# A change to a kernel

A Trainium2 kernel in raw Bass. Each change is traced through the code before it is run; then its result is given, and at the end why.

## The inputs

From the reference program:

~~~python
D_MODEL = 1024
BATCH = 1
SEQ = 512
DEPTH = 2
N_MIXERS = 2
N_A_LAYERS = (DEPTH + 1) // 2
N_B_LAYERS = DEPTH // 2
RMS_EPS = 1e-6
NEG_INF = -1e30
A_GROUPS = ((128, 1), (512, 4), (2048, 16))
A_N_GROUPS = len(A_GROUPS)
A_HEADS = 16
A_HEAD_DIM = D_MODEL // A_HEADS
A_WIDTH = A_HEADS * A_HEAD_DIM
A_IN_WIDTH = A_N_GROUPS * 3 * A_WIDTH
ROPE_THETA = 10000.0
B_HEADS = 4
B_KEY_DIM = D_MODEL // 2 // B_HEADS
B_VAL_DIM = D_MODEL // B_HEADS
B_QK_WIDTH = B_HEADS * B_KEY_DIM
B_V_WIDTH = B_HEADS * B_VAL_DIM
B_GATE_RANK = 16
B_GATE_TAU = 16.0
B_CHUNK = 64
B_IN_WIDTH = 2 * B_QK_WIDTH + 2 * B_V_WIDTH + 2 * B_GATE_RANK
FFN_HIDDEN = -(-8 * D_MODEL // (3 * 256)) * 256
MIX_WIDTH = D_MODEL
N_HEADS = 8
QK_NOPE_DIM = 64
QK_ROPE_DIM = 32
V_HEAD_DIM = 64
Q_LORA_RANK = 384
KV_LORA_RANK = 256
ATTN_WIDTH = N_HEADS * V_HEAD_DIM
Q_BLOCK = 128
CONV_WIDTH = MIX_WIDTH - ATTN_WIDTH
CONV_GROUPS = 8
CONV_K = 3
PROJ_WIDTH = sum(PROJ_SPLITS)
D_FF = 2816
N_MOD = 9
def setup_inputs(seed=0):
    out = dict(first_inputs(seed))
    for name, value in second_inputs(seed + 1).items():
        if name != "x":
            out[name + "_2"] = value
    return out
def setup_inputs(seed=0):
    import zlib
    import numpy as np
    out = dict(_drawn_inputs(seed))
    spreads = {}
    factors = {'a_q_norm': 8.0,
     'a_k_norm': 8.0,
     'b_gate_bias_f': 2.941,
     'b_gate_bias_b': 2.733,
     'b_out_norm': 4.473,
     'q_a_norm_2': 4.09,
     'ffn2_norm_2': 3.193,
     'ffn1_norm_2': 3.742,
     'attn_out_norm_2': 2.996,
     'conv_out_norm_2': 2.797}
    for name, (base, spread) in spreads.items():
        noise = np.random.default_rng([zlib.crc32(name.encode()), seed]).standard_normal(out[name].shape)
        drawn = base * np.exp(spread * noise) if base else spread * noise
        out[name] = __import__('jax').numpy.asarray(drawn.astype(out[name].dtype))
    for name, factor in factors.items():
        out[name] = (out[name] * factor).astype(out[name].dtype)
    return out
~~~

## The kernel

This version passes the check below. Parts that the changes do not touch are left out, as marked.

~~~python
from contextlib import ExitStack, contextmanager
import concourse.bass as bass
from concourse import mybir
F32 = mybir.dt.float32
F32R = mybir.dt.float32r
U8 = mybir.dt.uint8
BF16 = mybir.dt.bfloat16
I32 = mybir.dt.int32
ACT = mybir.ActivationFunctionType
ALU = mybir.AluOpType
ds = bass.ds
P = 128
T = 512
D = 1024
KT = D // P
FT = 22
PARTS = ((0, 8), (8, 7), (15, 7))
# ... lines 18 to 20 left out
ADA_COLS = 1536
ADA_M = ADA_COLS // P
ADA_RING = 4
ADA_STEPS = (0, 1, 3, 4)
ADA_TURNS = ((0, 1), (2, 3), (4,), (5,), (6,), (7,), (), ())
# ... lines 26 to 33 left out
MIXER_COLS = [{"q": 3 * P, "kv": 2 * P}.get(kind, D) for kind, _ in MIXER] + [D, D]
# ... lines 35 to 37 left out
    at = 0
# ... lines 39 to 54 left out
        for var, per, _ in self.loops:
# ... lines 56 to 60 left out
    def slot(self, a=0):
        return (self.p + a) % RING
# ... lines 63 to 65 left out
        for var, _, uses in self.loops:
            c = c + var * uses[s]
        return c * 16
    def step(self):
        self.uses[self.slot()] += 1
        self.n += 1
        self.p += 1
# ... lines 73 to 83 left out
    def link(self, ins):
        self.mark(ins)
        self.sync()
@contextmanager
def tile_loop(eng, pos, iters, per, uses=None, chain=None, links=0):
    start, marks, before = pos.n, chain.n if chain else 0, list(pos.uses)
# ... lines 90 to 102 left out
    pos.n = start + per * iters
    pos.uses = [b + u * iters for b, u in zip(before, uses)]
class NormSems:
    def __init__(self, sem, name, kt):
        self.kt = kt
# ... lines 108 to 120 left out
        self.first, self.every, self.set, self.kt = first, every, set, sems.kt
# ... lines 122 to 127 left out
def program(nc, A, out):
    ctx = ExitStack()
    with ctx:
# ... lines 131 to 167 left out
        ones = fixed("ones", [P, 2])
# ... lines 169 to 187 left out
        beside = Region(norm_at, norm_end)
# ... lines 189 to 198 left out
        nmax1 = attn1("nmax1", [P, 8])
        lsum1 = attn1("lsum1", [P, 8])
# ... lines 201 to 207 stand in the diff
        vg = gla("vg", [P, 4, D])
        rg = gla("rg", [P, KT, T])
        zg = gla("zg", [32, T])
# ... lines 211 to 246 left out
        blk2.at = max(blk2.at, ffn1st.at)
        gs = blk2("gs", [P, 2, 3, 8])
        shift = blk2("shift", [P, 2, 3, 8])
        gate = blk2("gate", [P, 2, 3, 8])
# ... lines 251 to 258 left out
        psP = ctx.enter_context(nc.psum_tensor("psP", [P, RING, T], F32))
        psS = ctx.enter_context(nc.psum_tensor("psS", [P, 2, 2 * T], F32))
        psM = ctx.enter_context(nc.psum_tensor("psM", [P, T], F32))
# ... lines 262 to 279 left out
        N_attn, N_ffn0, N_gla, N_ffn1 = (Norm(x_norms, k) for k in range(4))
        N_f1, N_mix, N_f2 = (Norm(x_norms, 4 + k, 3) for k in range(3))
# ... lines 282 to 294 left out
        F0 = Ffn("ffn0", N_ffn0, A["gu1"][0], A["down1"][0], 0)
        F1 = Ffn("ffn1", N_ffn1, A["gu1"][1], A["down1"][1], 1)
        F2 = Ffn("b2ffn1", N_f1, A["gu2"], A["down2"], None)
        F3 = Ffn("b2ffn2", N_f2, A["gu3"], A["down3"], None)
# ... lines 299 to 303 left out
        mix_ready = sem("mix_ready")
# ... lines 305 to 321 left out
        a_split = (lambda kt: a_hi[:, kt, :]), (lambda kt: a_lo[:, kt, :])
# ... lines 323 to 326 left out
        def _(sp):
            pos = TilePos()
            def load(src, cols=D):
                sp.wait_ge(lo_done, pos.free(0))
                sp.dma_start(raw[:, pos.slot(), 0:cols], src).then_inc(landed[pos.slot()], 16)
# ... lines 332 to 345 left out
            def ffn(F, l, after_first=None):
# ... lines 347 to 349 left out
                for n, (f0, nf) in enumerate(PARTS):
# ... lines 351 to 357 left out
                    for j in range(6 * (nf // 3), 2 * nf):
                        load(one(F.gu, l * 2 * FT + 2 * f0 + j))
                    cols = slice(f0 * P, (f0 + nf) * P)
                    if F.ada is None:
                        load_many(lambda m: one(F.down, l * KT + m)[:, cols], KT, nf * P)
                    else:
                        for m in range(KT):
                            load(one(F.down, m)[:, cols], nf * P)
                            for k in ADA_TURNS[m]:
                                ada(first + KT + k, k % ADA_RING)
                    if n == 0 and after_first:
                        after_first()
            sp.dma_start(par[:, :], A["par"]).then_inc(consts_in, 16)
            sp.dma_start(ident[:, :], A["ident"]).then_inc(consts_in, 16)
# ... lines 372 to 415 left out
        def _(act):
            pos = TilePos()
            chain = Chain(act, scalar_chain)
            copy = ACT.Copy
            def hi(a, cols):
                act.wait_ge(landed[pos.slot(a)], pos.landed(a))
                act.wait_ge(tile_done, pos.free(a))
                s = pos.slot(a)
                nc.scalar.activation(w_hi[:, s, 0:cols], raw[:, s, 0:cols], copy).then_inc(hi_done, 1)
            def evac(func=copy, m=P, **kw):
                act.wait_ge(tile_done, pos.count(RING + 1))
                act.wait_ge(y_used, pos.free(0))
                s = pos.slot()
                nc.scalar.activation(ybuf[0:m, s, :], psP[0:m, s, :], func, **kw).then_inc(evac_done, 1)
# ... lines 430 to 439 stand in the diff
                elif gate_col is None:
                    evac()
                else:
                    evac(scale=gate_col(m))
# ... lines 444 to 446 left out
            def norm(N, l, dst, sh=None, only_std=False, only_hi=False):
                if not only_hi:
                    std(N, l)
                if only_std:
                    return
                for m in range(N.kt):
                    act.wait_ge(N.t_ready, N.turns(l) * N.kt + (m + 1))
                    if sh is None:
                        i = nc.scalar.activation(dst(m), tb[:, m % 2, :], copy)
                    else:
                        i = nc.scalar.activation(dst(m), tb[:, m % 2, :], ACT.Identity, bias=sh(m))
                    i.then_inc(N.hi_ready, 1)
            def rotation():
                act.wait_ge(angle_ready, 1)
                nc.scalar.activation(rope2[:, :], ang[:, :], ACT.Sin).then_inc(sin_ready, 1)
            def ffn(l, nxt, gate_col=None, after_second=None):
                for n, (f0, nf) in enumerate(PARTS):
                    if n == 2 and after_second:
# ... lines 465 to 484 stand in the diff
            act.wait_ge(consts_in, 32)
            nc.scalar.activation(spare[:, :], pc("c", 0, 8), copy).then_inc(evac_done, RING)
            hi(0, D)
            hi(1, D)
            norm(N_attn, 0, h_split[0])
            nc.scalar.activation(cact[:, :], pc("c", 0, 8), ACT.Silu).then_inc(cact_ready, 1)
            nc.scalar.preload_act_table_set("natural_log_exp_and_others")
            def attention(t, s):
                def copied(u):
                    act.wait_ge(turned1, s * 8 + (u + 1))
                    nc.scalar.activation(probT1[:, u % 2, :], psS[:, 1, 0:T], copy).then_inc(probT1_ready, 1)
# ... lines 496 to 500 left out
                for i in range(9):
                    if t is not None:
                        y = pos.slot()
                        act.wait_ge(tile_done, pos.count(RING + 1))
# ... lines 505 to 532 left out
                if s is not None:
                    act.wait_ge(pv1_done, s * 4 + 4)
                    act.wait_ge(mix_ready, s + 1)
                    nc.scalar.activation(o1[:, :].rearrange("p (q r) -> p r q", r=4),
                                         psM[:, :].rearrange("p (r q) -> p r q", r=4), copy).then_inc(o1_ready, 1)
# ... lines 538 to 540 left out
            attention(0, None)
            with tile_loop(act, pos, 3, 18) as it:
# ... lines 543 to 552 stand in the diff
                nc.scalar.activation(soft[:, :], logit[:, :], ACT.Abs).then_inc(soft_done, 1)
                act.wait_ge(soft_done, 3 * c + 1)
# ... lines 555 to 557 left out
            def exps(c):
                act.wait_ge(bcum_ready, c + 1)
# ... lines 560 to 575 stand in the diff
            with act.Fori(0, 4) as h:
                for d in range(2):
                    act.wait_ge(ket_done, h * 2 + (d + 1))
                    nc.scalar.activation(ket[:, d, :, :], psS[:, d, 0:T].rearrange("p (b c) -> p b c", c=P), copy)\
                        .then_inc(ket_ready, 1)
                for b in range(4):
                    act.wait_ge(og_done, h * 4 + (b + 1))
                    src = psP[:, 2, 0:256] if b % 2 == 0 else psM[:, 0:256]
# ... lines 584 to 601 stand in the diff
                norm(N_cq, l, cq_split[0], only_hi=True)
                norm(N_ckv, l, ckv_split[0], only_hi=True)
                ahead = iter(MIXER_COLS[2:])
                def next_tile(short=False):
                    if not short:
                        hi(2, next(ahead))
# ... lines 608 to 617 left out
                def turned(h, i):
                    act.wait_ge(turned2, l * 32 + (h * 4 + i + 1))
                    n = (i + 1) * P
                    nc.scalar.activation(probT2[:, 0:n], psS[:, 0, T:T + n], copy).then_inc(probT2_ready, 1)
                def outputs(h):
                    act.wait_ge(pv2_done, l * 32 + (h * 4 + 4))
                    nc.scalar.activation(attn[:, h // 2, :], psM[:, :], copy).then_inc(o2_ready, 1)
# ... lines 625 to 649 left out
                    if h in (0, 2, 4):
                        next_tile()
# ... lines 652 to 660 stand in the diff
            pos = TilePos()
            def slot_ready(a=0):
                pe.wait_ge(lo_done, pos.count(RING + 1 + a))
                pe.wait_ge(evac_done, pos.free(a))
            def highs(rhs, n, kt, s):
                hi, lo = w_hi[:, s, kt * P:kt * P + P], w_lo[:, s, kt * P:kt * P + P]
                nc.tensor.matmul(psP[:, s, :], hi, rhs[0](kt), start=(n == 0), stop=False)
                nc.tensor.matmul(psP[:, s, :], lo, rhs[0](kt), start=False, stop=False)
            def lows(K, rhs, n, kt, s):
                mm = nc.tensor.matmul(psP[:, s, :], w_hi[:, s, kt * P:kt * P + P], rhs[1](kt), start=False, stop=(n == K - 1))
                if n == K - 1:
                    mm.then_inc(tile_done, 1)
            def keep_warm(count):
                for _ in range(count):
                    nc.tensor.matmul(psS[:, 1, 0:320], ident[:, :], par[:, 0:320], start=True, stop=True)
            def tile(K, rhs, before=None, beside=None):
                slot_ready()
                for kt in range(K):
                    if before:
                        before(kt)
                    for work in (beside or {}).get(kt, ()):
                        work()
                    highs(rhs, kt, kt, pos.slot())
                    lows(K, rhs, kt, kt, pos.slot())
                for work in (beside or {}).get(K, ()):
                    work()
                pos.step()
            def tiles(count, K, rhs, before=None):
                if count >= RING:
                    with tile_loop(pe, pos, count // RING, RING):
                        for j in range(RING):
                            tile(K, rhs, before=before if j == 0 else None)
                for j in range(count % RING):
                    tile(K, rhs)
# ... lines 695 to 706 left out
            def token_sums(src, dst):
                for b in range(4):
                    mm = nc.tensor.matmul(dst[:, b:b + 1], src[:, b * P:(b + 1) * P], ones[:, 0:1],
# ... lines 710 to 714 left out
            def spread(N, l, dst):
                pe.wait_ge(N.rstd_ready, N.turns(l) + 1)
                for b in range(4):
# ... lines 718 to 738 stand in the diff
                if a == 0:
                    pe.wait_ge(ada_used, ADA_RING + (g + 1) * KT)
# ... lines 741 to 747 stand in the diff
            def ffn(F, l):
                for n, (f0, nf) in enumerate(PARTS):
                    if n == 0:
                        two_tiles(KT, h_split, h_wait(F.norm, l))
                    tiles(2 * nf - (2 if n == 0 else 0), KT, h_split)
                    def a_wait(kt):
                        if kt == 0 or kt == nf - 1:
                            pe.wait_ge(F.a_ready, l * FT + (f0 + (nf if kt else nf - 1) + 1))
                    if F.ada is None:
                        tiles(KT, nf, a_split, before=a_wait)
# ... lines 758 to 768 stand in the diff
            keep_warm(3)
            for q in range(4):
                pe.wait_ge(x_summed, q + 1)
                mm = token_sums(x_squares[:, 2 * q, :], psM[:, 4 * q:4 * q + 4])
            mm.then_inc(N_attn.stat_ready, 1)
# ... lines 774 to 780 stand in the diff
                        if i > 0:
                            pe.wait_ge(hvar_ready, t * 6 + i)
                        for b in range(4):
                            mm = nc.tensor.matmul(psS[:, 1, 768 + 2 * b:770 + 2 * b], sq1[:, i % 2, b * P:(b + 1) * P],
                                                  headsum[:, :], start=True, stop=True)
                        mm.then_inc(stat1_ready, 1)
                    else:
                        back = -2 if i < 8 else -1
                        pe.wait_ge(evac_done, pos.count(RING + 1 + back))
                        if i == 6:
                            pe.wait_ge(hvar_ready, t * 6 + 6)
                        else:
                            pe.wait_ge(y_used, pos.count(RING + back))
                        for b in range(4):
                            mm = nc.tensor.transpose(psS[:, 1, T + b * P:T + (b + 1) * P],
                                                     ybuf[:, pos.slot(back), b * P:(b + 1) * P], ident[:, :])
                        mm.then_inc(vturn_done, 1)
                def third(i):
# ... lines 799 to 803 left out
                    for b in range(4):
                        mm = nc.tensor.transpose(psS[:, 1, b * P:(b + 1) * P],
                                                 rstd_wide[:, i % 2, 2 * b:2 * b + 2, :].rearrange("p a c -> p (a c)"),
                                                 ident[:, :])
                    mm.then_inc(bc1_ready, 1)
                def scores(r):
# ... lines 810 to 818 left out
                    for j in range(4):
                        a, e = max(0, 64 - P * j), min(256, T + 64 - P * j)
                        for o in (0, 64):
                            mm = nc.tensor.matmul(psS[32 * j:32 * j + 32, 0, 8 * o + a:8 * o + e],
                                                  q1[o:o + 64, s_at, 0, r * P + 32 * j:r * P + 32 * j + 32],
                                                  k1[o:o + 64, s_at, 0, P * j - 64 + a:P * j - 64 + e], start=True, stop=True)
                            if j == 3:
                                mm.then_inc(scores1, 1)
                def turn(u, i):
                    pe.wait_ge(prob1_ready, s * 8 + (u + 1))
                    if u % 2:
                        pe.wait_ge(probT1_ready, s * 8 + u)
                    elif i is not None and i >= 3:
                        pe.wait_ge(qk1_ready, t * 6 + (i - 2))
                    for j in range(4):
                        mm = nc.tensor.transpose(psS[:, 1, j * P:(j + 1) * P], prob1[:, u % 2, j * P:(j + 1) * P], ident[:, :])
                    mm.then_inc(turned1, 1)
                def weigh(r, i):
                    pe.wait_ge(probT1_ready, s * 8 + (2 * r + 2))
                    if r == 0:
                        pe.wait_ge(o1_ready, s + 1)
                        pe.wait_ge(y_used, pos.count(RING - i))
# ... lines 841 to 844 left out
                    for j in range(4):
                        for h, o in heads:
# ... lines 847 to 852 left out
                            nc.tensor.matmul(out_q, v1[:, s_at, 0, j, o:o + 64], p_q, start=False, stop=False)
                    for h, o in heads:
# ... lines 855 to 875 stand in the diff
                    elif s is not None or i > 1:
                        tile(KT, h_split, beside=beside)
                    if i >= 1:
                        second(i - 1)
                    if 2 <= i < 8:
                        third(i - 2)
            attention(0, None, 0, None)
            with tile_loop(pe, pos, 3, 18) as it:
# ... lines 884 to 894 stand in the diff
                    pe.wait_ge(y_used, pos.count(RING - 3))
                for b in range(4):
                    mm = nc.tensor.transpose(psS[:, i % 2, b * P:(b + 1) * P],
                                             ybuf[:, pos.slot(-2), b * P:(b + 1) * P], ident[:, :])
                mm.then_inc(vgturn_done, 1)
            def logits(c):
                if c == 0:
                    pe.wait_ge(gla_in, 48)
                    pe.wait_ge(y_used, pos.count(RING - 2))
# ... lines 904 to 907 left out
            two_tiles(KT, h_split, h_wait(N_gla, 0))
# ... lines 909 to 915 left out
            pe.wait_ge(y_used, pos.count(RING - 8))
            with pe.Fori(0, 4) as h:
                pe.wait_ge(gmix_ready, h * 2 + 1)
                for d in range(2):
                    pe.wait_ge(kq_ready, h * 2 + (d + 1))
                    for b in range(4):
                        c = slice(b * P, (b + 1) * P)
                        mm = nc.tensor.matmul(psP[:, d, c], kd[:, d, c], qd[:, d, c], start=True, stop=True)
                    mm.then_inc(intra_done, 1)
                    for b in range(4):
                        mm = nc.tensor.transpose(psS[:, d, b * P:(b + 1) * P], ke[:, d, b * P:(b + 1) * P], ident[:, :])
                    mm.then_inc(ket_done, 1)
# ... lines 928 to 939 left out
                for b in range(4):
# ... lines 941 to 950 left out
                    for k, (rows, lhs, rhs) in enumerate(steps):
                        mm = nc.tensor.matmul(bank[rows, :], lhs, rhs, start=(k == 0), stop=(k == len(steps) - 1),
                                              skip_group_check=True)
                    mm.then_inc(og_done, 1)
                pe.wait_ge(on_ready, h + 1)
                for e in range(2):
                    for b in range(4):
                        mm = nc.tensor.transpose(psS[:, e, b * P:(b + 1) * P], og[:, b, e * P:(e + 1) * P], ident[:, :])
                    mm.then_inc(ot_done, 1)
            tiles(KT, KT, a_split, before=lambda kt: pe.wait_ge(gmix_ready, 9) if kt == 0 else None)
# ... lines 961 to 967 stand in the diff
                tiles(4, KT, h_split)
# ... lines 969 to 975 left out
                def turn_values():
                    pe.wait_ge(evac_done, pos.count(RING))
                    for b in range(4):
                        mm = nc.tensor.transpose(psS[:, 1, T + b * P:T + (b + 1) * P],
                                                 ybuf[:, pos.slot(-1), b * P:(b + 1) * P], ident[:, :])
                    mm.then_inc(v2turn_done, 1)
                def scores(h, i):
                    if i == 0:
                        pe.wait_ge(qk2_ready, l * 8 + (h + 1))
                    if i >= 2:
                        pe.wait_ge(masked2, l * 32 + (h * 4 + i - 1))
                    n = (i + 1) * P
                    nc.tensor.matmul(psS[:, i % 2, 0:n], q2[0:96, i * P:n], k2[0:96, 0:n], start=True, stop=True)\
                        .then_inc(scores2, 1)
                def turn(h, i):
                    pe.wait_ge(prob2_ready, l * 32 + (h * 4 + i + 1))
                    for j in range(i + 1):
                        mm = nc.tensor.transpose(psS[:, 0, T + j * P:T + (j + 1) * P],
                                                 prob2[:, i % 2, j * P:(j + 1) * P], ident[:, :])
                    mm.then_inc(turned2, 1)
                def weigh(h, i):
                    pe.wait_ge(probT2_ready, l * 32 + (h * 4 + i + 1))
                    if i == 0:
                        pe.wait_ge(y_used, pos.count(RING))
                        if h % 2 == 0 and h > 0:
                            pe.wait_ge(o2_ready, l * 4 + h // 2)
                    o = 64 * (h % 2)
                    for j in range(i + 1):
                        mm = nc.tensor.matmul(psM[o:o + 64, i * P:(i + 1) * P], v2[:, j, :],
                                              probT2[:, j * P:(j + 1) * P], start=(j == 0), stop=(j == i))
                    mm.then_inc(pv2_done, 1)
                for h in range(8):
# ... lines 1008 to 1013 left out
                    tile(3, cq_split, before=h_wait(N_cq, l) if h == 0 else None,
                         beside={1: late(weigh, 1), 2: late(turn, 2), 3: late(weigh, 2)})
# ... lines 1016 to 1046 left out
        def _(dve):
# ... lines 1048 to 1050 left out
            def lo_of(a, cols):
                dve.wait_ge(hi_done, pos.count(a + 1))
                s = pos.slot(a)
                v.tensor_tensor(w_lo[:, s, 0:cols], raw[:, s, 0:cols], w_hi[:, s, 0:cols].bitcast(F32), ALU.subtract)\
                    .then_inc(lo_done, 1)
            def y(m=P):
                dve.wait_ge(evac_done, pos.count(RING + 1))
                return ybuf[0:m, pos.slot(), :]
            def used(ins, n=1, wait=True):
                ins.then_inc(y_used, n)
                pos.step()
                if wait:
                    dve.wait_ge(y_used, pos.count(RING))
            def stand(i):
                v.memset(spare[:, i:i + 1], 0.0)
            def squares(N, m, src, into):
                if m == 0:
                    ins = v.tensor_tensor(into[:, :], src, src, ALU.mult)
                elif m == KT - 1:
                    ins = v.tensor_tensor(sq[:, :], src, src, ALU.mult)
                else:
                    chain.link(v.tensor_tensor(sq[:, :], src, src, ALU.mult))
                    ins = v.tensor_tensor(into[:, :], into[:, :], sq[:, :], ALU.add)
# ... lines 1074 to 1107 left out
            def scaled(N, l, src, g, dst, sh=None, bc=None):
                dve.wait_ge(N.bc_ready, N.turns(l) + 1)
                def rest(m):
                    dve.wait_ge(N.hi_ready, N.turns(l) * N.kt + (m + 1))
                    hi, low = dst[0](m).bitcast(F32), dst[1](m)
# ... lines 1113 to 1127 left out
            def norm(N, l, g, sh=None):
                if N is not N_attn:
                    variance(N, l, D, None, True)
                finish_rstd(N, l)
                scaled(N, l, lambda m: xT[:, m, :], g, h_split, sh)
            def residual(m, N=None, gate_col=None):
                if N is not None and m == KT - 1:
                    used(v.memset(spare[:, 7:8], 0.0), wait=False)
                    dve.wait_ge(tile_done, pos.count(RING))
                    src = psP[:, pos.slot(-1), :]
                    if gate_col is None:
                        i = v.tensor_tensor(xT[:, m, :], xT[:, m, :], src, ALU.add)
                    else:
                        i = v.scalar_tensor_tensor(xT[:, m, :], src, gate_col(m), xT[:, m, :], ALU.mult, ALU.add)
                    i.then_inc(evac_done, 1)
                    dve.wait_ge(evac_done, pos.count(RING))
                    squares(N, m, xT[:, m, :], acc)
                    return
                used(v.tensor_tensor(xT[:, m, :], xT[:, m, :], y(), ALU.add), wait=N is not None)
# ... lines 1147 to 1159 stand in the diff
            def a_at(m):
                if isinstance(m, int):
                    return a_hi[:, m, :], a_lo[:, m, :]
                return (a_hi[:, ds(m, 1), :].rearrange("p a t -> p (a t)"),
                        a_lo[:, ds(m, 1), :].rearrange("p a t -> p (a t)"))
# ... lines 1165 to 1177 left out
            def mods_of(g):
                dve.wait_ge(ada_summed, g + 1)
                c = slice(g * ADA_M, (g + 1) * ADA_M)
                v.tensor_tensor(mods[:, c], psS[:, 0, T:T + ADA_M], pc("b_ada", g * ADA_M, ADA_M), ALU.add)\
                    .then_inc(mods_done, 1)
            def ffn(F, l, N, nxt, after_first=None, gate_col=None):
                def ada(g, kt, it=None):
                    c = g * KT + kt
                    if it is None:
# ... lines 1187 to 1223 stand in the diff
                    if n == 0 and after_first:
                        after_first()
            chain.mark(v.memset(ones[:, :], 1.0))
# ... lines 1227 to 1242 left out
            var, _, _, aux = smalls(0)
# ... lines 1244 to 1247 left out
            v.scalar_tensor_tensor(var, psM[:, 12:16], 1.0 / D, aux, ALU.mult, ALU.add).then_inc(N_attn.var_ready, 1)
# ... lines 1249 to 1256 left out
            def attention(t, s, t_at):
                def sums(i):
                    dve.wait_ge(stat1_ready, t * 6 + (i + 1))
                    v.tensor_scalar(hvar[:, :], psS[:, 1, 768:776], 1.0 / 64, EPS, ALU.mult, ALU.add).then_inc(hvar_ready, 1)
                def widen(i):
                    dve.wait_ge(hrstd_ready, t * 6 + (i + 1))
                    def last(inv, aux):
                        v.scalar_tensor_tensor(rstd_wide[:, i % 2, :, :],
                                               aux.rearrange("p (a o) -> p a o", o=1).broadcast_to((P, 8, 64)), 1.5,
                                               inv.rearrange("p (a o) -> p a o", o=1).broadcast_to((P, 8, 64)),
                                               ALU.add, ALU.mult).then_inc(wide_ready, 1)
# ... lines 1268 to 1332 left out
                if s is not None:
                    dve.wait_ge(o1_ready, s + 2)
                    hi, low = a_at(s)
                    chain.link(v.tensor_copy(hi, o1[:, :]))
                    v.tensor_tensor(low, o1[:, :], hi.bitcast(F32), ALU.subtract).then_inc(mix_ready, 1)
            attention(0, None, 0)
            with tile_loop(dve, pos, 3, 18, chain=chain, links=PAIRS_LINKS) as it:
# ... lines 1340 to 1354 stand in the diff
            for d in range(2):
                i = v.tensor_copy(pick[:, d, :].rearrange("p (b c) -> p b c", c=P),
                                  pairs[:, d, :].rearrange("p (b c) -> p b c", b=1).broadcast_to((P, 4, P)))
                chain.link(i)
# ... lines 1359 to 1364 left out
            def gate_sums(c):
# ... lines 1366 to 1370 left out
                turn = slice(None, None, -1) if c % 2 else slice(None)
                v.tensor_tensor_scan(bcum[:, turn], segment[:, :], logit[:, turn], 0.0, ALU.mult, ALU.add)\
                    .then_inc(bcum_ready, 1)
            def values(i):
# ... lines 1375 to 1387 stand in the diff
                    pos.step()
# ... lines 1389 to 1394 stand in the diff
                chain.loops.append((h, GLA_LINKS))
                v.tensor_copy(vh[:, :, :], vg[:, :, ds(h * 256, 256)]).then_inc(vh_ready, 1)
# ... lines 1397 to 1431 left out
                v.tensor_scalar(var, ssg[:, :], 1.0 / 256, EPS, ALU.mult, ALU.add).then_inc(gvar_ready, 1)
# ... lines 1433 to 1438 left out
                for e in range(2):
# ... lines 1440 to 1445 left out
                    hi, low = a_at(h * 2 + e)
                    chain.link(v.tensor_copy(hi, om))
                    v.tensor_tensor(low, om, hi.bitcast(F32), ALU.subtract).then_inc(gmix_ready, 1)
# ... lines 1449 to 1451 left out
            def layer_consts(l):
                def mod(j):
                    return mods[:, l * 72 + j * 8:l * 72 + j * 8 + 8]
                dve.wait_ge(mods_done, 6 * (l + 1))
                for k, name in enumerate(("ffn1", "mix", "ffn2")):
                    v.scalar_tensor_tensor(gs[:, l, k, :], mod(3 * k + 1), 1.0, lc(l, name, 0, 8), ALU.add, ALU.mult)
                    v.tensor_copy(shift[:, l, k, :], mod(3 * k))
                    i = v.tensor_scalar(gate[:, l, k, :], mod(3 * k + 2), 1.0, 1.0 if k == 1 else 0.5, ALU.add, ALU.mult)
                i.then_inc(lpar_ready, 1)
                dve.wait_ge(lpar_ready, l + 1)
# ... lines 1462 to 1483 stand in the diff
                chain.sync()
                chain.link(v.tensor_tensor(k2[64:96, :], pe2[0:32, :], prod[0:32, :], ALU.add))
# ... lines 1486 to 1490 left out
                ahead = iter(MIXER_COLS[2:])
# ... lines 1492 to 1564 left out
                       (lambda m: a_hi[:, 4 + m, :], lambda m: a_lo[:, 4 + m, :]), bc=psS[:, 1, T:2 * T])
                heads_squares(7)
# ... lines 1567 to 1575 stand in the diff
                v.scalar_tensor_tensor(xT[:, m, :], xT[:, m, :], pc("final_norm", m), psS[:, 0, 0:T], ALU.mult, ALU.mult)\
                    .then_inc(LAST[0].t_ready, 1)
# ... lines 1578 to 1582 left out
def _layout(x):
# ... lines 1584 to 1586 left out
    A = {}
# ... lines 1588 to 1657 left out
def kernel(**inputs):
# ... lines 1659 to 1663 left out
    A = {n: nc.dram_tensor("in_" + n, a.shape, mybir.dt.from_np(a.dtype), kind="ExternalInput").ap()
# ... lines 1665 to 1670 left out
~~~

## The check

Each version is built for the chip and then run in the instruction-level simulator with its race detector on. The run must end, and the outputs must be finite and agree with the reference within bounds. A version can fail by a data race, a semaphore race, a deadlock, NaN or inf, wrong values, a read of memory that it has not written, or a refusal by the build. The simulator fills memory that was never written with NaN and refuses most reads of bytes that still belong to an earlier tile.

## Change 1, to the kernel above

~~~diff
--- before.py
+++ after.py
@@ -201,7 +201,7 @@
         linv1 = attn1("linv1", [P, 8])
         ffn1st = Region(shared_at, SBUF_END)
         adaw = ffn1st("adaw", [P, ADA_RING, ADA_COLS])
-        ada_acc = ffn1st("ada_acc", [P, ADA_COLS])
+        ada_acc = ffn1st("ada_acc", [P, 2, ADA_COLS])
         gla = Region(shared_at + 2 * D * 4, SBUF_END)
         qg = gla("qg", [P, 4, T])
         kg = gla("kg", [P, 4, T])
@@ -430,10 +430,10 @@
                 pos.step()
             def project(gate_col=None):
                 for m in range(KT):
-                    hi(2, D)
                     if m == KT - 2:
                         nc.scalar.activation(warm[:, :], ident[:, 0:1], ACT.Sqrt)
                     residual(m == KT - 1, m, gate_col)
+                    hi(2, D)
             def residual(last, m, gate_col):
                 if last:
                     pos.step()
@@ -465,20 +465,20 @@
                         after_second()
                     with tile_loop(act, pos, nf // 3, 6):
                         for j in range(6):
+                            evac(ACT.Silu if j % 2 == 0 else copy)
                             hi(2, D)
-                            evac(ACT.Silu if j % 2 == 0 else copy)
                     rest = 2 * (nf % 3)
-                    after = (D, D) if n + 1 < len(PARTS) else nxt
+                    after = (D, D, D) if n + 1 < len(PARTS) else nxt
                     shapes = [D] * rest + [nf * P] * KT + list(after)
                     for j in range(rest):
-                        hi(2, shapes[j + 2])
                         evac(ACT.Silu if j % 2 == 0 else copy)
+                        hi(2, shapes[j + 3])
                     if n + 1 == len(PARTS):
                         nc.scalar.activation(warm[:, :], ident[:, 0:1], ACT.Sqrt)
                     for m in range(KT):
-                        if shapes[rest + m + 2]:
-                            hi(2, shapes[rest + m + 2])
                         residual(n + 1 == len(PARTS) and m == KT - 1, m, gate_col)
+                        if shapes[rest + m + 3]:
+                            hi(2, shapes[rest + m + 3])
             for q in range(4):
                 act.wait_ge(x_in[q], 16)
                 nc.scalar.activation(x_squares[:, 2 * q + 1, :], xT[:, 2 * q + 1, :], ACT.Square).then_inc(squared, 1)
@@ -543,10 +543,11 @@
                 attention(it * 2 + 1, it * 2)
                 attention(it * 2 + 2, it * 2 + 1)
             attention(7, 6)
+            hi(2, D)
             attention(None, 7)
             project()
             norm(N_ffn0, 0, h_split[0])
-            ffn(0, (D, D))
+            ffn(0, (D, D, D))
             norm(N_gla, 0, h_split[0])
             def log_gate(c):
                 act.wait_ge(logit_ready, c + 1)
@@ -560,16 +561,17 @@
                 nc.scalar.activation(eplus[:, c, :], bcum[:, :], ACT.Exp, scale=1.0 / 16)
                 nc.scalar.activation(decay[:, c, :], bcum[:, (63 if c % 2 == 0 else 0)::64], ACT.Exp, scale=1.0 / 16)
                 nc.scalar.activation(eminus[:, c, :], bcum[:, :], ACT.Exp, scale=-1.0 / 16).then_inc(ebuf_ready, 1)
+            evac(m=32)
             hi(2, D)
-            evac(m=32)
             for j in range(1, 25):
-                hi(2, D)
                 if j < 5:
                     evac(scale=float(P) ** -0.5)
                 elif j < 17:
                     evac()
                 else:
                     evac(ACT.Silu)
+                if j < 24:
+                    hi(2, D)
                 c, odd = divmod(j - 3, 2)
                 if 0 <= c < 8:
                     (exps if odd else log_gate)(c)
@@ -584,18 +586,18 @@
                     nc.scalar.activation(og[:, b, :], src, copy).then_inc(og_ready, 1)
                 act.wait_ge(gvar_ready, h + 1)
                 nc.scalar.activation(small[:, 0, 1, :], small[:, 0, 0, :], ACT.Sqrt).then_inc(gstd_ready, 1)
+            hi(2, D)
             project()
             norm(N_ffn1, 0, h_split[0])
-            ffn(0, (D, D), after_second=rotation)
+            ffn(0, (D, D, D), after_second=rotation)
             for l in range(2):
                 act.wait_ge(lpar_ready, l + 1)
                 norm(N_f1, l, h_split[0], lambda m: shift[:, l, 0, m:m + 1])
-                ffn(l, (D, D), lambda m: gate[:, l, 0, m:m + 1])
+                ffn(l, (D, D, D), lambda m: gate[:, l, 0, m:m + 1])
                 norm(N_mix, l, h_split[0], lambda m: shift[:, l, 1, m:m + 1])
                 for m in range(5):
+                    evac()
                     hi(2, D)
-                    evac()
-                hi(2, D)
                 evac(m=64)
                 std(N_cq, l)
                 std(N_ckv, l)
@@ -652,9 +654,10 @@
                 outputs(7)
                 norm(N_co, l, lambda m: a_hi[:, 4 + m, :], only_hi=True)
                 norm(N_ao, l, lambda m: a_hi[:, m, :])
+                hi(2, D)
                 project(lambda m: gate[:, l, 1, m:m + 1])
                 norm(N_f2, l, h_split[0], lambda m: shift[:, l, 2, m:m + 1])
-                ffn(l, (D, D) if l == 0 else (0, 0), lambda m: gate[:, l, 2, m:m + 1])
+                ffn(l, (D, D, D) if l == 0 else (0, 0, 0), lambda m: gate[:, l, 2, m:m + 1])
             std(*LAST)
         @block.tensor
         def _(pe):
@@ -718,21 +721,15 @@
                     mm = nc.tensor.transpose(dst[:, b * P:(b + 1) * P],
                                              small[:, N.set, 2, b:b + 1].broadcast_to((P, P)), ident[:, :])
                 mm.then_inc(N.bc_ready, 1)
-            def norm(N, l, fill=None):
+            def norm(N, l):
                 pe.wait_ge(N.head_ready, N.turns(l))
                 token_sums(acc, psM).then_inc(N.head_stat, 1)
                 keep_warm(1)
                 pe.wait_ge(N.acc_ready, N.turns(l) + 1)
                 token_sums(sq, psS[:, 1, T:2 * T]).then_inc(N.stat_ready, 1)
-                if fill:
-                    fill(0, 5)
-                else:
-                    keep_warm(2)
+                keep_warm(2)
                 spread(N, l, psS[:, 0, 0:T])
-                if fill:
-                    fill(5, ADA_M)
-                else:
-                    keep_warm(2)
+                keep_warm(2)
             def h_wait(N, l):
                 return lambda kt, low=True: pe.wait_ge(N.h_ready if low else N.hi_ready, N.turns(l) * N.kt + (kt + 1))
             def ada_sums(g, a, e):
@@ -741,7 +738,7 @@
                     if g:
                         pe.wait_ge(mods_done, g)
                 for k in range(a, e):
-                    mm = nc.tensor.matmul(psS[:, 0, T + k:T + k + 1], ada_acc[:, k * P:(k + 1) * P], ones[:, 0:1],
+                    mm = nc.tensor.matmul(psS[:, 0, T + k:T + k + 1], ada_acc[:, g % 2, k * P:(k + 1) * P], ones[:, 0:1],
                                           start=True, stop=True)
                 if e == ADA_M:
                     mm.then_inc(ada_summed, 1)
@@ -758,11 +755,12 @@
                     else:
                         g = (F.ada * len(PARTS) + n) * 2
                         for m in range(KT):
-                            tile(nf, a_split, before=a_wait if m == 0 else None)
-                            if m == 0:
-                                ada_sums(g, 0, ADA_M)
-                        if n + 1 < len(PARTS):
-                            ada_sums(g + 1, 0, ADA_M)
+                            beside = {}
+                            if m == 1:
+                                beside = {k: [lambda k=k: ada_sums(g, 2 * k - 2, 2 * k)] for k in range(1, 7)}
+                            elif m == KT - 1:
+                                beside = {k: [lambda k=k: ada_sums(g + 1, 2 * k - 2, 2 * k)] for k in range(1, 7)}
+                            tile(nf, a_split, before=a_wait if m == 0 else None, beside=beside)
             pe.wait_ge(consts_in, 32)
             pe.wait_ge(vector_chain, 1)
             nc.tensor.matmul(psP[:, 0, 0:1], ident[:, :], ones[:, 0:1], start=True, stop=True).then_inc(tile_done, RING)
@@ -774,7 +772,7 @@
             keep_warm(2)
             spread(N_attn, 0, psS[:, 0, 0:T])
             keep_warm(2)
-            def attention(t, s, t_at, s_at):
+            def attention(t, s, t_at, s_at, ahead=None):
                 def second(i):
                     if i < 6:
                         pe.wait_ge(sq1_ready, t * 6 + (i + 1))
@@ -855,21 +853,30 @@
                         mm = nc.tensor.matmul(psM[o:o + 64, r * P:(r + 1) * P], v1[:, s_at, 2, r, o:o + 64],
                                               probT1[:, h, 384:384 + P], start=False, stop=True)
                     mm.then_inc(pv1_done, 1)
+                if t is None:
+                    scores(0)
+                    second(8)
+                    ahead(3)
+                    for r in range(4):
+                        if r < 3:
+                            scores(r + 1)
+                        turn(2 * r, None)
+                        ahead(1)
+                        turn(2 * r + 1, None)
+                        ahead(2)
+                        weigh(r, 0)
+                        ahead(2 if r < 3 else 0)
+                    return
                 for i in range(9):
                     beside = {}
                     if s is not None:
-                        r, j = i // 2, i if t is not None else None
+                        r = i // 2
                         if i % 2:
-                            beside = {3: [lambda: turn(2 * r, j)], 6: [lambda: turn(2 * r + 1, j)]}
+                            beside = {3: [lambda: turn(2 * r, i)], 6: [lambda: turn(2 * r + 1, i)]}
                         else:
-                            beside = {1: [lambda: weigh(r - 1, j or 0)] if i else [], 3: [lambda: scores(r)] if i < 8 else []}
+                            beside = {1: [lambda: weigh(r - 1, i)] if i else [], 3: [lambda: scores(r)] if i < 8 else []}
                         if i == 0:
                             beside[5] = [lambda: second(8)]
-                    if t is None:
-                        for k in sorted(beside):
-                            for work in beside[k]:
-                                work()
-                        continue
                     if s is None and i == 0:
                         two_tiles(KT, h_split, h_wait(N_attn, 0))
                         pe.wait_ge(attn1_in, 128)
@@ -884,11 +891,27 @@
                 attention(it * 2 + 1, it * 2, 1, 0)
                 attention(it * 2 + 2, it * 2 + 1, 0, 1)
             attention(7, 6, 1, 0)
-            attention(None, 7, None, 1)
-            tiles(KT, KT, a_split, before=lambda kt: pe.wait_ge(mix_ready, 9) if kt == 0 else None)
+            units = iter([(kt, a) for kt in range(KT - 1) for a in range(2)] + [(kt, 2) for kt in range(KT - 1)])
+            def first_three(count):
+                for _ in range(count):
+                    kt, a = next(units)
+                    if kt == 0:
+                        slot_ready(a)
+                    pe.wait_ge(mix_ready, kt + 2)
+                    highs(a_split, kt, kt, pos.slot(a))
+                    lows(KT, a_split, kt, kt, pos.slot(a))
+            attention(None, 7, None, 1, first_three)
+            assert next(units, None) is None
+            pe.wait_ge(mix_ready, 9)
+            for a in range(3):
+                highs(a_split, KT - 1, KT - 1, pos.slot(a))
+                lows(KT, a_split, KT - 1, KT - 1, pos.slot(a))
+            for a in range(3):
+                pos.step()
+            tiles(KT - 3, KT, a_split)
             norm(N_ffn0, 0)
             ffn(F0, 0)
-            norm(N_gla, 0, lambda a, e: ada_sums(5, a, e))
+            norm(N_gla, 0)
             def turn_v(i):
                 pe.wait_ge(evac_done, pos.count(RING - 1))
                 if i >= 2:
@@ -961,7 +984,7 @@
             norm(N_ffn1, 0)
             ffn(F1, 0)
             for l in range(2):
-                norm(N_f1, l, None if l else lambda a, e: ada_sums(11, a, e))
+                norm(N_f1, l)
                 ffn(F2, l)
                 norm(N_mix, l)
                 two_tiles(KT, h_split, h_wait(N_mix, l))
@@ -1147,13 +1170,13 @@
                 if N is not None:
                     squares(N, m, xT[:, m, :], acc)
             def gated(slot_of_a, F, before, ahead):
-                lo_of(2, ahead[0]) if ahead[0] else None
                 g = ybuf[:, pos.slot(), :]
                 pos.step()
-                lo_of(2, ahead[1]) if ahead[1] else None
+                lo_of(2, ahead[0])
                 up = y()
                 dve.wait_ge(F.a_ready, before + 1)
                 used(v.tensor_tensor(prod[:, :], g, up, ALU.mult), 2)
+                lo_of(2, ahead[1])
                 hi, low = slot_of_a
                 chain.link(v.tensor_copy(hi, prod[:, :]))
                 v.tensor_tensor(low, prod[:, :], hi.bitcast(F32), ALU.subtract).then_inc(F.a_ready, 1)
@@ -1187,37 +1210,38 @@
                         at, loads, done = cact[:, kt:kt + 1], c // ADA_RING + 1, c + ADA_RING
                     else:
                         at, loads, done = cact[:, ds(it * 4 + kt, 1)], it + (c // ADA_RING + 1), it * 4 + (c + ADA_RING)
+                    total = ada_acc[:, g % 2, :]
                     dve.wait_ge(ada_landed[kt % ADA_RING], loads * 16)
                     dve.wait_ge(ada_used, done)
                     w = adaw[:, kt % ADA_RING, :]
                     if it is None and kt == 0:
-                        i = v.tensor_scalar(ada_acc[:, :], w, at, None, ALU.mult)
+                        i = v.tensor_scalar(total, w, at, None, ALU.mult)
                     else:
-                        i = v.scalar_tensor_tensor(ada_acc[:, :], w, at, ada_acc[:, :], ALU.mult, ALU.add)
+                        i = v.scalar_tensor_tensor(total, w, at, total, ALU.mult, ALU.add)
                     i.then_inc(ada_used, 1)
                 for n, (f0, nf) in enumerate(PARTS):
                     g = None if F.ada is None else (F.ada * len(PARTS) + n) * 2
                     if g is not None:
                         if n:
                             mods_of(g - 1)
-                        chain.link(v.memset(ada_acc[:, :], 0.0))
+                        chain.link(v.memset(ada_acc[:, 0, :], 0.0))
                     with tile_loop(dve, pos, nf // 3, 6, chain=chain, links=3) as it:
                         for j in range(3):
                             gated(a_at(it * 3 + j), F, l * FT + it * 3 + (f0 + j), (D, D))
                             for kt in ((0, 1), (2,), (3,))[j] if g is not None else ():
                                 ada(g, kt, it)
                     rest = nf % 3
-                    after = (D, D) if n + 1 < len(PARTS) else nxt
+                    after = (D, D, D) if n + 1 < len(PARTS) else nxt
                     shapes = [D] * (2 * rest) + [nf * P] * KT + list(after)
                     for j in range(rest):
-                        gated(a_at(nf - rest + j), F, l * FT + (f0 + nf - rest + j), shapes[2 * j + 2:2 * j + 4])
+                        gated(a_at(nf - rest + j), F, l * FT + (f0 + nf - rest + j), shapes[2 * j + 3:2 * j + 5])
                     for m in range(KT):
-                        c = shapes[2 * rest + m + 2]
+                        c = shapes[2 * rest + m + 3]
+                        residual(m, N if n + 1 == len(PARTS) else None, gate_col)
                         if c:
                             lo_of(2, c)
-                        residual(m, N if n + 1 == len(PARTS) else None, gate_col)
                         if g is not None:
-                            if m == 0:
+                            if m == 2:
                                 mods_of(g)
                             for k in ADA_TURNS[m]:
                                 ada(g + 1, k)
@@ -1340,15 +1364,16 @@
                 attention(it * 2 + 1, it * 2, 1)
                 attention(it * 2 + 2, it * 2 + 1, 0)
             attention(7, 6, 1)
+            lo_of(2, D)
             attention(None, 7, None)
             def project(N, gate_col=None):
                 for m in range(KT):
+                    residual(m, N, gate_col)
                     lo_of(2, D)
-                    residual(m, N, gate_col)
             project(N_ffn0)
             norm(N_ffn0, 0, lambda m: pc("ffn_norm", m))
             dve.wait_ge(cact_ready, 1)
-            ffn(F0, 0, N_gla, (D, D))
+            ffn(F0, 0, N_gla, (D, D, D))
             norm(N_gla, 0, lambda m: pc("attn_norm", KT + m))
             mods_of(5)
             dve.wait_ge(gla_in, 48)
@@ -1375,13 +1400,12 @@
                 dve.wait_ge(vgturn_done, i + 1)
                 v.tensor_copy(vg[:, :, i * P:(i + 1) * P], psS[:, i % 2, 0:T].rearrange("p (b c) -> p b c", c=P))\
                     .then_inc(y_used, 1)
+            used(v.tensor_copy(zg[:, :], y(32)))
             lo_of(2, D)
-            used(v.tensor_copy(zg[:, :], y(32)))
             for j in range(1, 25):
                 c, odd = divmod(j - 3, 2)
                 if 0 <= c < 8:
                     (gate_sums if odd else biased)(c)
-                lo_of(2, D)
                 if 10 <= j < 18:
                     values(j - 10)
                 if 9 <= j < 17:
@@ -1389,6 +1413,8 @@
                 else:
                     dst = qg[:, j - 1, :] if j < 5 else kg[:, j - 5, :] if j < 9 else rg[:, j - 17, :]
                     used(v.tensor_copy(dst, y()))
+                if j < 24:
+                    lo_of(2, D)
             chain.link(v.memset(attng, 0.0))
             with dve.Fori(0, 4) as h:
                 start = chain.n
@@ -1462,22 +1488,22 @@
             def in_first_ffn():
                 angles()
                 layer_consts(0)
+            lo_of(2, D)
             project(N_ffn1)
             norm(N_ffn1, 0, lambda m: pc("ffn_norm", KT + m))
-            ffn(F1, 0, N_f1, (D, D), in_first_ffn)
+            ffn(F1, 0, N_f1, (D, D, D), in_first_ffn)
             for l in range(2):
                 norm(N_f1, l, lambda m: gs[:, l, 0, m:m + 1], lambda m: shift[:, l, 0, m:m + 1])
                 if l == 0:
                     mods_of(11)
                     signs()
-                ffn(F2, l, N_mix, (D, D), (lambda: layer_consts(1)) if l == 0 else None, lambda m: gate[:, l, 0, m:m + 1])
+                ffn(F2, l, N_mix, (D, D, D), (lambda: layer_consts(1)) if l == 0 else None, lambda m: gate[:, l, 0, m:m + 1])
                 norm(N_mix, l, lambda m: gs[:, l, 1, m:m + 1], lambda m: shift[:, l, 1, m:m + 1])
                 for m in range(5):
-                    lo_of(2, D)
                     N, dst, k, into = (N_cq, cq, m, acc) if m < 3 else (N_ckv, ckv, m - 3, acc2)
                     used(v.tensor_copy(dst[:, k, :], y()))
                     squares(N, k, dst[:, k, :], into)
-                lo_of(2, D)
+                    lo_of(2, D)
                 yk = y(64)
                 chain.mark(v.tensor_tensor(pe2[0:32, :], yk[0:32, :], rope2[0:32, :], ALU.mult))
                 used(v.tensor_tensor(prod[0:32, :], yk[32:64, :], rope2[32:64, :], ALU.mult))
@@ -1567,9 +1593,10 @@
                 rstd(N_ao, l, 512)
                 split_done(N_co, l)
                 scaled(N_ao, l, lambda m: attn[:, m, :], lambda m: lc(l, "attn_out", m), a_split)
+                lo_of(2, D)
                 project(N_f2, lambda m: gate[:, l, 1, m:m + 1])
                 norm(N_f2, l, lambda m: gs[:, l, 2, m:m + 1], lambda m: shift[:, l, 2, m:m + 1])
-                ffn(F3, l, N_f1, (D, D) if l == 0 else (0, 0), None, lambda m: gate[:, l, 2, m:m + 1])
+                ffn(F3, l, N_f1, (D, D, D) if l == 0 else (0, 0, 0), None, lambda m: gate[:, l, 2, m:m + 1])
             rstd(*LAST, D, head=True)
             dve.wait_ge(LAST[0].bc_ready, LAST[0].turns(LAST[1]) + 1)
             for m in range(KT):
~~~

### Trace

1. Hunks in order.
- `ada_acc` becomes `[P, 2, ADA_COLS]`: 6144 bytes more per partition in `ffn1st`.
- ACT `project` and `ffn`: `hi(2, ..)` moves after `residual` or `evac`. `after` has three entries, and shape indices go from +2 to +3.
- ACT before `attention(None, 7)`, in the gated layer, before the projections and in the mixer head: a `hi` added, moved or dropped at each; `nxt` is `(D, D, D)` or `(0, 0, 0)`.
- PE `norm` loses `fill`. `ada_sums` reads `ada_acc[:, g % 2, ..]` and runs as `beside` work in down tiles 1 and 7.
- PE `attention` with `t is None` calls `ahead`; `first_three` builds three projection tiles together in `psP`.
- DVE `gated`, `ffn`, `project`, gated layer and mixer head: `lo_of(2, ..)` moves after the consuming step. `mods_of(g)` moves from m == 0 to m == 2. `ada` writes `total = ada_acc[:, g % 2, :]`.
- The SP block has no hunk.

2. Ring depth. `psP` is `[P, RING, T]` fp32, `psS` takes 8 KiB and `psM` 2 KiB per partition. The Trainium skill's PSUM page gives 16 KiB, so RING is at most 3; `hi(2, ..)` beside live slots 0 and 1 needs 3. RING is 3.

3. What the moved `hi` prepares. Before, at tile n, `hi(2)` prepared n+2 and then `evac` stepped. Now the step comes first, so `hi(2)` prepares n+3, in the slot tile n just left. The hidden `pos.free(a)` bounds the slot reuse. DVE's `lo_of(2, ..)` after `pos.step()` waits `hi_done` for `pos.count(3)`, which also covers tile n+3.

4. Do the counts balance? Attention ends with two prepared tiles; the added `hi(2, D)` makes three. `project` then prepares its tiles 3 to 7 and three of the FFN, and `nxt = (D, D, D)` carries three onward. In the gated layer 24 calls on top of three prepare tiles 3 to 26, two beyond its 25; the later `hi(2, D)` restores three. The mixer's five calls prepare tiles 3 to 7 of a six-tile head, leaving two. ACT and DVE agree in each place.

5. Widths in a part with nf = 7. The loop runs 12 tiles and prepares 3 to 14; tile 14 is the first down tile, loaded only to 896 columns yet copied with `D`. Its last 128 columns hold tile 11's data from the same slot, so they were written. The down matmuls use `kt` below 7 and never read them. ACT and DVE use the same width. No wrong value follows.

6. Accumulators and PSUM. `ada_sums(g, ..)` runs in down tile 1 at kt 1 to 6, inside nf = 7 or 8, and ends at e = 12. It writes `psS[:, 0, T..]`, a different bank from the open `psP` group. `ada_sums(g + 1)` in tile 7 waits `mods_done` at least g + 1, supplied by `mods_of(g)` at m == 2. The memset of half 0 for part n follows `mods_of(g - 1)`, so the earlier PE reads are finished. In `gla`, offset 24576 begins `vg`; the extra half lies over `vg`, whose first printed writer on DVE follows `mods_of(5)`. The total of `blk2` after its `max` cannot be formed from printed lines.

7. The split attention. `ahead` takes 3 units, then 3 + 2 for each of r = 0, 1, 2, and 3 for r = 3: 21 in all. `units` has 14 + 7 = 21. The `kt` values wait `mix_ready` 2 to 8, for earlier mixes, and the last wait is 9. Slot 2 gets its `slot_ready` at kt 0, with its weights from the added `hi` and `lo_of` before `attention(None, 7)`.

8. Now the unchanged SP stream against the deeper lookahead. In the down phase with `F.ada` set, SP runs `load(one(F.down, m)[:, cols], nf * P)`, then `for k in ADA_TURNS[m]: ada(first + KT + k, k % ADA_RING)`. With `ADA_TURNS = ((0, 1), (2, 3), (4,), (5,), ...)` the order is: down 0, ada 0, ada 1, down 1, ada 2, ada 3, down 2, ada 4, down 3, ada 5, and so on. Ada 4 goes into ring slot 0, which holds ada 0. Can down 3 be issued before DVE has used ada 0?

9. DVE's order in the down phase, part 0 of F0, g = 0. At m = 0:
- `c = shapes[2 * rest + 0 + 3]`, with rest = 2 and nf = 8: `shapes[7]`, the width of down 3, which is 1024.
- `residual(0, ..)` consumes down 0 and steps.
- `lo_of(2, 1024)` waits for `hi_done` of down 3.
- Only after that does `for k in ADA_TURNS[0]` run `ada(1, 0)` and `ada(1, 1)`.

ACT's `hi` for down 3 waits on `landed` for that slot, so on SP's load of down 3.

10. What SP needs for ada 4. DVE's `ada` gives the bookkeeping: `done = c + ADA_RING`, each call ending in `.then_inc(ada_used, 1)`. Load index 8 + 4 = 12 reuses the slot of index 8, which is `ada(1, 0)`. That use waits for 12 and raises `ada_used` to 13. SP's body of `ada` is left out, but a load that preserves slot 0 must wait for 13; without a wait the DMA would overwrite `adaw[:, 0, :]` before its read.

11. The loop closes. DVE waits for `hi_done` of down 3; ACT waits for its landing; SP stands at ada 4 before `load` of down 3; ada 4 waits for `ada(1, 0)`, behind DVE's own `lo_of`. PE cannot help: down 1 and 2 are already prepared, and its `ada_sums(0)` needs `ada_used` 12, already met.

12. Does the old order avoid this? At m = 0 the old `lo_of(2)` needed down 2, behind only ada 0 to 3, whose slots were freed by group g's k = 4 to 7 in the loop. At m = 1 it needed down 3 behind ada 4, and `ada(g + 1, 0)` had run at m = 0. That lookahead had exactly this slack; one more tile uses it up.

13. The gate-and-up loop is looser: at trip 1, weight loads 4 to 7 need uses of 0 to 3, made in trip 0 after pairs 0 to 2. Even pair 2 of trip 0, preparing tiles 7 and 8, needs at most 4 and 5, after 0 and 1 are used in pair 0. The exact SP lines there are left out.

14. Forecast. The deadlock is met in the first FFN's first part, on every schedule, given a protective ring wait in SP's hidden `ada`. If that wait were absent the fault would be a race on `adaw` instead; space in `blk2` is an unseen, smaller risk. The version is expected to hang at `lo_of` of down tile 3.

Verdict before the run: it deadlocks (chance of passing: 4 in 100).

### Result

The version deadlocked.

~~~text
DeadlockException: Deadlock detected!
simulate(): machine quiescent with 6 timeline(s) still parked — deadlock:
  Core 0: SP waits for DVE, DVE waits for ACT, ACT waits for SP.
  The program has branches, so an instruction said to be still to come may never run.
  Core 0: SP is stuck at I-426 (DMACopy, kernel.py:349): ada_used (Sem171) is 12 and must be >= 13. DVE I-21116 (TensorScalarPtr, kernel.py:1218) would add 1, but comes 2 instructions after I-21113, where DVE is stuck; 67 more instructions would add to it.
  Core 0: DVE is stuck at I-21113 (TensorTensor, kernel.py:1077): hi_done (Sem103) is 99 and must be >= 100. ACT I-3892 (Activation, kernel.py:424) would add 1, but comes 1 instruction after I-3891, where ACT is stuck; 403 more instructions would add to it.
  Core 0: ACT is stuck at I-3891 (EventSemaphore, just before kernel.py:424): landed0 (Sem100) is 528 and must be >= 544. SP I-428 (DMACopy, kernel.py:331) would add 16, but comes 1 instruction after I-426, where SP is stuck; 112 more instructions would add to it.
  Core 0: PL is stuck at I-26587 (EventSemaphore): barrier_Pool_Activation_PE_DVE_SP_gather (Sem96) is 0 and must be >= 4. SP I-26584 (Drain, just after kernel.py:413) would add 1, but comes 896 instructions after I-426, where SP is stuck; 3 more instructions would add to it.
  Core 0: PE is stuck at I-10239 (EventSemaphore, just before kernel.py:670): lo_done (Sem104) is 102 and must be >= 103. DVE I-21113 (TensorTensor, kernel.py:1077) would add 1, but DVE is stuck at it; 403 more instructions would add to it.
~~~

## Trying a fix

Steps 9 to 11 found this fault: `ada_used` stands at 12 and SP needs 13, DVE lacks `hi_done` 100, and ACT lacks `landed0` 544. DVE's `ada(g + 1, k)` must run before the deeper `lo_of(2, c)`; moving it keeps the lookahead and SP's order.

~~~diff
--- before.py
+++ after.py
@@ -1239,6 +1239,4 @@
                         c = shapes[2 * rest + m + 3]
                         residual(m, N if n + 1 == len(PARTS) else None, gate_col)
-                        if c:
-                            lo_of(2, c)
                         if g is not None:
                             if m == 2:
@@ -1246,4 +1244,6 @@
                             for k in ADA_TURNS[m]:
                                 ada(g + 1, k)
+                        if c:
+                            lo_of(2, c)
                     if n == 0 and after_first:
                         after_first()
~~~

Uses 0 and 1 now precede preparation of down 3, freeing SP's ada 4 and 5; each later pair follows likewise, and use 7 precedes preparation of the next part's first tile. `mods_of(g)` at m == 2 needs only down tile 1, already finished. Tile counts and space are unchanged. The remaining risk is a fault hidden behind this hang, such as an unprinted SP wait before the third FFN tile or a race in a later layer. Chance of passing: 84 in 100.

The patched version passed the check.

The run confirms that the reorder clears the hang and that no other fault the check catches lay behind it; the patched version was not run on a chip. The patch cures the fault and keeps the three-tile lookahead. It gives up preparing tile m + 3 before the up to two `ada` steps of tile m. "must run before" holds only while SP's order stays: issuing the loads of `for k in ADA_TURNS[m]:` one down tile later would be another place.

## Why change 1 failed

The deciding rule, from the code and the message, is in-order issue on each engine with a wait cycle. Before the change, DVE first asked for down 3 at m = 1, after `ada(1, 0)` had run at m = 0. A chip would likely hang too (not run); the Trainium skill's page on debugging hangs names unsatisfiable semaphore waits as a cause.

The trace in hindsight. Steps 8 to 11 decided it and hold, confirmed by the message. Step 12 rightly found why the old order had one tile of slack.

Step 10 inferred the protective wait from DVE's bookkeeping, since SP's `ada` body is left out; the message shows SP stuck on exactly that wait, which closes step 14's alternative of a race on `adaw`. Step 3 leaned on the hidden `pos.free(a)`, and step 13 on hidden SP lines. The doubt over `blk2` space is settled: the program was built, and the patched version differs only in the order of DVE's steps in the down phase.

To carry over. When a change deepens the lookahead on a consuming engine, replay the unchanged loader queue: for each tile now awaited earlier, check every ring-slot wait queued in front of its load against work that the waiting engine, or an engine that it holds up, does only afterwards.
